# A change to a kernel

A Trainium2 kernel in Tile for eight cores. Each change is traced through the code before it is run; then its result is given, and at the end why.

## The inputs

From the reference program:

~~~python
D_MODEL = 1024
BATCH = 1
SEQ = 256
DEPTH = 2
ATTN_HEADS = 8
HEAD_DIM = 64
ATTN_WIDTH = ATTN_HEADS * HEAD_DIM
CONV_GROUPS = 8
CONV_WIDTH = D_MODEL - ATTN_WIDTH
CONV_KERNEL = 31
MIX_IN = 3 * ATTN_WIDTH + 2 * CONV_WIDTH
ROPE_THETA = 10000.0
MOBA_BLOCK = 256
MOBA_TOPK = 3
MOBA_Q_CHUNK = 32
PEER_HEADS = 8
PEER_NKEYS = 128
PEER_EXPERTS = PEER_NKEYS * PEER_NKEYS
PEER_QDIM = 256
PEER_HALF = PEER_QDIM // 2
PEER_TOPK = 16
PEER_TOK_CHUNK = 128
DEEPNORM_ALPHA = (2 * DEPTH) ** 0.25
DEEPNORM_BETA = (8 * DEPTH) ** -0.25
LN_EPS = 1e-5
kernel_name = "hymba_moba_conformer_peer_deepnorm"
_drawn_inputs = setup_float32
def setup_float32(seed: int = 0) -> dict:
    key = jax.random.key(0)
    ks = jax.random.split(key, 16)
    f32 = jnp.float32
    x = jax.random.normal(ks[0], (BATCH, SEQ, D_MODEL), f32)
    col_scale = jnp.concatenate([
        jnp.ones((2 * ATTN_WIDTH,), f32),
        jnp.full((ATTN_WIDTH,), DEEPNORM_BETA, f32),
        jnp.ones((2 * CONV_WIDTH,), f32)])
    w_in = jax.random.normal(ks[1], (DEPTH, D_MODEL, MIX_IN), f32) * D_MODEL ** -0.5 * col_scale
    conv_w = jax.random.normal(ks[2], (DEPTH, CONV_KERNEL, CONV_WIDTH), f32) * CONV_KERNEL ** -0.5
    conv_b = 0.01 * jax.random.normal(ks[3], (DEPTH, CONV_WIDTH), f32)
    conv_ln_g = 1.0 + 0.01 * jax.random.normal(ks[4], (DEPTH, CONV_WIDTH), f32)
    conv_ln_b = 0.01 * jax.random.normal(ks[5], (DEPTH, CONV_WIDTH), f32)
    w_out = jax.random.normal(ks[6], (DEPTH, D_MODEL, D_MODEL), f32) * D_MODEL ** -0.5 * DEEPNORM_BETA
    ln1_g = 1.0 + 0.01 * jax.random.normal(ks[7], (DEPTH, D_MODEL), f32)
    ln1_b = 0.01 * jax.random.normal(ks[8], (DEPTH, D_MODEL), f32)
    peer_wq = jax.random.normal(ks[9], (DEPTH, D_MODEL, PEER_HEADS * PEER_QDIM), f32) * D_MODEL ** -0.5
    peer_keys = jax.random.normal(ks[10], (DEPTH, PEER_HEADS, 2, PEER_NKEYS, PEER_HALF), f32) * PEER_HALF ** -0.5
    peer_u = jax.random.normal(ks[11], (DEPTH, PEER_EXPERTS, D_MODEL), f32) * D_MODEL ** -0.5
    peer_v = jax.random.normal(ks[12], (DEPTH, PEER_EXPERTS, D_MODEL), f32) * DEEPNORM_BETA
    ln2_g = 1.0 + 0.01 * jax.random.normal(ks[13], (DEPTH, D_MODEL), f32)
    ln2_b = 0.01 * jax.random.normal(ks[14], (DEPTH, D_MODEL), f32)
    return {"x": x, "w_in": w_in, "conv_w": conv_w, "conv_b": conv_b,
            "conv_ln_g": conv_ln_g, "conv_ln_b": conv_ln_b, "w_out": w_out,
            "ln1_g": ln1_g, "ln1_b": ln1_b, "peer_wq": peer_wq, "peer_keys": peer_keys,
            "peer_u": peer_u, "peer_v": peer_v, "ln2_g": ln2_g, "ln2_b": ln2_b}
def setup_float32(seed=0):
    import zlib
    import numpy as np
    out = dict(_drawn_inputs(seed))
    spreads = {}
    factors = {'conv_b': 2.841, 'conv_ln_g': 3.419, 'conv_ln_b': 3.476}
    for name, (base, spread) in spreads.items():
        noise = np.random.default_rng([zlib.crc32(name.encode()), seed]).standard_normal(out[name].shape)
        drawn = base * np.exp(spread * noise) if base else spread * noise
        out[name] = __import__('jax').numpy.asarray(drawn.astype(out[name].dtype))
    for name, factor in factors.items():
        out[name] = (out[name] * factor).astype(out[name].dtype)
    return out
def setup_inputs():
    return {k: jnp.asarray(v).astype(jnp.bfloat16) for k, v in setup_float32(0).items()}
~~~

## The kernel

This version passes the check below. Parts that the changes do not touch are left out, as marked.

~~~python
import contextlib
import numpy as np
import concourse.bass as bass
from concourse import mybir
from concourse.masks import make_causal_mask, make_identity
F32 = mybir.dt.float32
BF16 = mybir.dt.bfloat16
F16 = mybir.dt.float16
I32 = mybir.dt.int32
ALU = mybir.AluOpType
ACTF = mybir.ActivationFunctionType
AX = mybir.AxisListType
P = 128
NC = 8
T = 256
TL = 32
KD = 8
# ... lines 18 to 30 left out
def _rope_tables():
# ... lines 32 to 37 left out
    tab = np.zeros((P, 2, T), np.float32)
# ... lines 39 to 41 left out
def kernel(tc, ins, outs):
    nc = tc.nc
    V, S, G, PE, SP = nc.vector, nc.scalar, nc.gpsimd, nc.tensor, nc.sync
    out = outs[0]
    x_in = ins["x"]
    w_in, w_out = ins["w_in"], ins["w_out"]
    SYNC = mybir.DependencyInfo(mybir.DependencyClass.Sync, mybir.DependencyReason.DATA)
    es = contextlib.ExitStack()
    with es:
        pool = lambda name, bufs: es.enter_context(tc.sbuf_pool(name=name, bufs=bufs))
        cst = pool("cst", 1)
        xch = pool("xch", 1)
        wk = pool("wk", 1)
        wk2 = pool("wk2", 2)
# ... lines 56 to 78 stand in the diff
        vpid = V.partition_id()
        def load_win(l):
            w = wk.tile([P, KD, 576], BF16, name="w_in_t")
            src = w_in[l].rearrange("(k p) c -> p k c", p=P)
            def one(j, c0):
                return lambda: SP.dma_start(out=w[:, :, c0:c0 + 64], in_=src[:, :, bass.ds(pid * 64 + 512 * j, 64)])
            return w, [one(j, c0) for j, c0 in ((4, 384), (3, 256), (0, 0), (1, 64), (2, 512))]
        def prep_win(w, part):
            if part == 0:
                V.tensor_copy(out=w[:, :, 448:512], in_=w[:, :, 384:448])
                V.tensor_copy(out=w[:, :, 320:384], in_=w[:, :, 256:320])
                return
            src = w[:, :, 0:128].rearrange("p k (g h d) -> p k g h d", g=2, h=2)
            dst = w[:, :, 128:256].rearrange("p k (g h d) -> p k g h d", g=2, h=2)
            for h in range(2):
                for g in range(2):
                    V.tensor_copy(out=dst[:, :, g, h, :], in_=src[:, :, g, 1 - h, :])
# ... lines 96 to 106 stand in the diff
        S.preload_act_table_set("natural_log_exp_and_others")
        LQ = []
        def fill(n, inst=None):
            for i in range(n):
                if not LQ:
                    return
                d = LQ.pop(0)()
                if i == 0 and inst is not None:
# ... lines 115 to 124 stand in the diff
            ky_t[l] = ky = wk.tile([P, 2, P], BF16, name="ky")
            src = ins["peer_wq"][l].rearrange("(k p) c -> p k c", p=P)
            LQ.append(lambda: SP.dma_start(out=ky[:], in_=ins["peer_keys"][l, 0].rearrange("c k d -> k c d")))
            LQ.append(lambda: SP.dma_start(out=t[:, 0:4], in_=src[:, 0:4]))
            LQ.append(lambda: SP.dma_start(out=t[:, 4:8], in_=src[:, 4:8]))
        def q_u(l, a, b):
            def one(e):
                def f():
                    t = p_unat.tile([P, 1024], BF16, name="un")
                    us[l].append(t)
                    return SP.dma_start(out=t[:], in_=ins["peer_u"][l, e * P:(e + 1) * P, :])
                return f
            LQ.extend(one(e) for e in range(a, b))
        def q_v(l):
            def one(e):
                def f():
                    t = p_v.tile([P, 1024], BF16, name="vt")
                    vs[l].append(t)
                    return SP.dma_start(out=t[:], in_=ins["peer_v"][l, e * P:(e + 1) * P, :])
                return f
            LQ.extend(one(e) for e in range(16))
        ident = cst.tile([P, P], BF16, name="ident")
# ... lines 147 to 172 stand in the diff
                k = 2 * k2 + kk
                for a in range(2):
                    PE.transpose(tp[:, kk, a * P:(a + 1) * P], x_sb[:, a, k * P:(k + 1) * P], ident[:])
# ... lines 176 to 192 stand in the diff
        G.iota(iota_2[:], pattern=[[1, P], [0, 2]], base=0, channel_multiplier=0,
               allow_small_or_imprecise_dtypes=True)
        iota_i = cst.tile([P, 16, 16], BF16, name="iota_i")
        G.iota(iota_i[:], pattern=[[1, 16], [0, 16]], base=0, channel_multiplier=0,
               allow_small_or_imprecise_dtypes=True)
        blocks = ((0, 1, 0, 16, 0), (1, 16, 0, 1, 16), (1, 4, 1, 8, 31), (4, 8, 1, 3, 52))
        io = cst.tile([P, 60], I32, name="io")
        for a0, a1, b0, b1, o in blocks:
# ... lines 201 to 212 stand in the diff
        def bc_t(ap, n):
# ... lines 214 to 230 stand in the diff
            V.tensor_copy(out=hb[:], in_=h[:])
            st = ps.tile([P, 2, TL], F32, name="st", tag="ps")
            for k in range(KD):
# ... lines 234 to 253 stand in the diff
            sem_i[0] += 1
            inc = cc.remote_dma_broadcast_einops(dst, src, remote_sem=sem, **kw)
# ... lines 256 to 307 stand in the diff
                V.tensor_copy(out=xk[:, k:k + 4, :].rearrange("p k (r t) -> p k r t", r=NC),
                              in_=src[:, :, k:k + 4, :].rearrange("p r k t -> p k r t"))
            return xk
# ... lines 311 to 317 stand in the diff
            def proj(c0, n=P):
                t = ps.tile([P, T], F32, name="pj", tag="ps")
                for k in range(KD):
                    m = PE.matmul(t[:], lhsT=w[:, k, c0:c0 + n], rhs=xT[:, :, k, :], start=k == 0, stop=k == KD - 1)
                return t, m
            g_ps, m_g = proj(384)
            eg = wk.tile([P, T], F32, name="eg")
            S.activation(out=eg[:], in_=g_ps[:], func=ACTF.Exp, scale=-1.0)
# ... lines 326 to 332 stand in the diff
            qk_ps, _ = proj(0)
            r1 = wk.tile([P, T], F32, name="r1")
            V.tensor_tensor(out=r1[:], in0=qk_ps[:], in1=rope[:, 0, :], op=ALU.mult)
            sw_ps, _ = proj(128)
            cv = ps.tile([P, T], F32, name="cv", tag="ps")
            for j in range(16):
                m_cv = PE.matmul(cv[:], lhsT=D[:, j, :], rhs=U[:, 2 * j:2 * j + T], start=j == 0, stop=j == 15)
            if l == 1:
                fill(6, m_g)
            r2 = wk.tile([P, T], F32, name="r2")
            V.tensor_tensor(out=r2[:], in0=sw_ps[:], in1=rope[:, 1, :], op=ALU.mult)
            qk = wk.tile([P, T], BF16, name="qk")
            V.tensor_tensor(out=qk[:], in0=r1[:], in1=r2[:], op=ALU.add)
            kk_ = wk.tile([64, T], BF16, name="kk_")
            V.tensor_copy(out=kk_[:], in_=qk[64:128, :])
# ... lines 348 to 355 stand in the diff
                PE.matmul(s_ps[:, 0:n], lhsT=qk[0:64, a * P:(a + 1) * P], rhs=kk_[:, 0:n], start=True, stop=False)
                PE.matmul(s_ps[:, n - P:n], lhsT=ident[:], rhs=cmask[:], start=False, stop=True)
                nmx = wk2.tile([P, 1], F32, name="nmx")
                V.tensor_reduce(out=nmx[:], in_=s_ps[:, 0:n], axis=AX.X, op=ALU.max, negate=True)
                pe_ = wk2.tile([P, T], BF16, name="pe_")
                ssum = wk2.tile([P, 1], F32, name="ssum")
# ... lines 362 to 433 stand in the diff
                q_wq(1)
# ... lines 435 to 523 stand in the diff
                qT = wk2.tile([P, 3, 16], BF16, name="qT")
                V.tensor_copy(out=qT[:], in_=tq[:])
                qvs.append(qT[:].rearrange("p q (b t) -> p q b t", t=2))
                gsl.append(wk.tile([P, NC, 16, 16], BF16, name="gs", tag=f"gs{j}"))
            def onehots(j, c):
                shp = [P, 4, P, 2]
                io2 = iota_2[:].unsqueeze(1).to_broadcast(shp)
# ... lines 531 to 538 stand in the diff
                    for t in range(4):
                        b, u = 2 * hf + t // 2, t % 2
                        PE.matmul(gp[:, t, :], lhsT=ohb[:, b, :, u], rhs=oha[:, b, :, u], start=True, stop=True)
                    t0 = 8 * c + 4 * hf
# ... lines 543 to 590 stand in the diff
                    m = PE.matmul(yr[:, k, 16 * j:16 * j + 16], lhsT=yd[j][:, k * P:(k + 1) * P], rhs=selM[:],
                                  start=True, stop=True)
                    if k == 0:
                        fill(n, m)
# ... lines 595 to 615 stand in the diff
                    ot = ps.tile([TL, 4, P], BF16, name="ot", tag="ps")
# ... lines 617 to 621 stand in the diff
~~~

## The check

Each version is built for the chip and then run in the instruction-level simulator with its race detector on. The run must end, and the outputs must be finite and agree with the reference within bounds. A version can fail by a data race, a semaphore race, a deadlock, NaN or inf, wrong values, a read of memory that it has not written, or a refusal by the build. The simulator fills memory that was never written with NaN and refuses most reads of bytes that still belong to an earlier tile. Tile gives a tile its slot at its first write; tiles of one tag take their slots in the order in which the code first writes them, while other ready work may be reordered; a deadlock over slots is found when the kernel is built.

## Change 1, to the kernel above

~~~diff
--- before.py
+++ after.py
@@ -56,23 +56,21 @@
         p_unat = pool("unat", 4)
         p_uT = pool("uT", 16)
         p_v = pool("v", 16)
-        ps = es.enter_context(tc.psum_pool(name="ps", bufs=4))
-        psy = es.enter_context(tc.psum_pool(name="psy", bufs=4))
+        ps = es.enter_context(tc.psum_pool(name="ps", bufs=8))
         es.enter_context(tc.manual_schedule())
-        cvd = xch.tile([64, NC, TL], F16, name="cvd")
-        mx = xch.tile([P, NC, TL], F16, name="mx")
+        cvd = xch.tile([P, 4, TL], F16, name="cvd")
+        mxa = xch.tile([P, 4, TL], F16, name="mxa")
         x1d = xch.tile([P, NC, KD, TL], F16, name="x1d")
         tkd = [xch.tile([16, NC, 3, 16], BF16, name=f"tkd{j}") for j in range(2)]
         gd = [xch.tile([P, NC, 16, 16], BF16, name=f"gd{j}") for j in range(2)]
         yd = [xch.tile([P, 1024], BF16, name=f"yd{j}") for j in range(2)]
         x2d = xch.tile([P, NC, KD, TL], F16, name="x2d")
-        wo = xch.tile([P, NC, 1024], BF16, name="wo")
-        fin = wo[0:TL]
+        fin = xch.tile([P, NC, 256], BF16, name="fin")
+        wo = wk.tile([P, NC, 1024], BF16, name="wo")
         x_sb = wk.tile([P, 2, 1024], BF16, name="x_sb", tag="gs0")
         SP.dma_start(out=x_sb[:, 0, :], in_=x_in[0, 0:P, :])
         S.dma_start(out=x_sb[:, 1, :], in_=x_in[0, P:2 * P, :])
-        cprm = cst.tile([P, 2, 64], BF16, name="cprm")
-        V.memset(cprm[:], 0.0)
+        cprm = cst.tile([64, 2, 64], BF16, name="cprm")
         S.dma_start(out=cprm[0:62, 0, :], in_=ins["conv_w"].rearrange("l t c -> (l t) c"))
         S.dma_start(out=cprm[62:64, 0, :], in_=ins["conv_b"][:, :])
         pid = SP.partition_id()
@@ -96,11 +94,13 @@
         w0, wl = load_win(0)
         for f in wl:
             f()
-        prm = cst.tile([64, P], BF16, name="prm")
+        prm = cst.tile([80, P], BF16, name="prm")
         for i, n in enumerate(("ln1_g", "ln1_b", "ln2_g", "ln2_b")):
             S.dma_start(out=prm[16 * i:16 * i + 16, :], in_=ins[n].rearrange("l (k c) -> (l k) c", c=P))
-        S.dma_start(out=cprm[64:80, 0, :], in_=ins["conv_ln_g"].rearrange("l (r c) -> (l r) c", c=64))
-        S.dma_start(out=cprm[80:96, 0, :], in_=ins["conv_ln_b"].rearrange("l (r c) -> (l r) c", c=64))
+        for i, n in enumerate(("conv_ln_g", "conv_ln_b")):
+            for l in range(2):
+                S.dma_start(out=prm[64 + 8 * i + 4 * l:68 + 8 * i + 4 * l, :].rearrange("q (r p) -> q r p", p=16),
+                            in_=ins[n][l].rearrange("(r q p) -> q r p", r=NC, q=4))
         rope_d = nc.inline_tensor(_rope_tables(), name="rope_tab")
         rope = cst.tile([P, 2, T], F32, name="rope")
         S.dma_start(out=rope[:], in_=rope_d[:])
@@ -115,10 +115,11 @@
                     tc.add_manual_dep(d.ins, inst.ins.name, SYNC, reason="pace the prefetch")
         def q_wo(l):
             t = wo
-            def one(p0, c0, r):
+            def one(h, q):
                 return lambda: SP.dma_start(
-                    out=t[p0:p0 + 64, r:r + 2], in_=w_out[l, c0 + 64 * r:c0 + 64 * r + 128, :].rearrange("(r c) d -> c r d", c=64))
-            LQ.extend(one(p0, c0, r) for r in range(0, NC, 2) for p0, c0 in ((0, 512), (64, 0)))
+                    out=t[:, 4 * (1 - h) + q, :],
+                    in_=w_out[l, 512 * h:512 * h + 512, :].rearrange("(r q p) d -> q r p d", r=NC, q=4)[q])
+            LQ.extend(one(h, q) for h in (1, 0) for q in range(4))
         wq_t, ky_t, us, vs = {}, {}, {0: [], 1: []}, {0: [], 1: []}
         def q_wq(l):
             wq_t[l] = t = wk.tile([P, KD, T], BF16, name="wq")
@@ -147,26 +148,29 @@
         make_identity(nc, ident[:])
         cmask = cst.tile([P, P], BF16, name="cmask")
         make_causal_mask(nc, cmask[:], mask_val=-1e30)
-        V.tensor_copy(out=cprm[:, 1, :], in_=cprm[:, 0, :])
         i2 = cst.tile([P, P], BF16, name="i2")
-        V.tensor_copy(out=i2[:], in_=ident[:])
-        V.tensor_copy(out=i2[0:64, 64:128], in_=ident[0:64, 0:64])
-        V.tensor_copy(out=i2[64:128, 0:64], in_=ident[64:128, 64:128])
-        pt2 = ps.tile([P, 512], BF16, name="pt2", tag="ps")
-        PE.transpose(pt2[:, 0:P], cprm[:].rearrange("p d c -> p (d c)"), ident[:])
-        cpt = cst.tile([P, P], F32, name="cpt")
-        V.tensor_copy(out=cpt[:, 0:64], in_=pt2[:, 0:64])
+        G.tensor_copy(out=i2[:], in_=ident[:])
+        G.tensor_copy(out=i2[0:64, 64:128], in_=ident[0:64, 0:64])
+        G.tensor_copy(out=i2[64:128, 0:64], in_=ident[64:128, 64:128])
+        U = wk.tile([P, 30 + T], F16, name="U")
+        G.memset(U[:], 0.0)
+        cc = es.enter_context(tc.collective(
+            replica_groups=[list(range(8))],
+            shared_outs=[cvd[:], mxa[:], x1d[:], tkd[0][:], tkd[1][:], gd[0][:], gd[1][:],
+                         yd[0][:], yd[1][:], x2d[:], fin[:]], sems=20))
+        cpt = cst.tile([P, 64], F32, name="cpt")
         def build_D(l):
             w2 = cst.tile([P, 16], BF16, name=f"w2_{l}")
             V.memset(w2[:], 0.0)
             V.tensor_copy(out=w2[0:64, 0:16], in_=cpt[0:64, 31 * l:31 * l + 31:2])
             V.tensor_copy(out=w2[64:128, 0:15], in_=cpt[64:128, 31 * l + 1:31 * l + 31:2])
             D = cst.tile([P, 16, P], BF16, name="convD")
-            G.tensor_tensor(out=D[:], in0=i2[:].unsqueeze(1).to_broadcast([P, 16, P]),
-                            in1=w2[:].unsqueeze(2).to_broadcast([P, 16, P]), op=ALU.mult)
+            for eng, a, b in ((G, 0, 10), (V, 10, 16)) if l == 0 else ((G, 0, 16),):
+                eng.tensor_tensor(out=D[:, a:b], in0=i2[:].unsqueeze(1).to_broadcast([P, b - a, P]),
+                                  in1=w2[:, a:b].unsqueeze(2).to_broadcast([P, b - a, P]), op=ALU.mult)
             return D
-        D0 = build_D(0)
         xT0 = wk.tile([P, NC, KD, TL], BF16, name="xT0", tag="gs1")
+        V.tensor_copy(out=cprm[:, 1, :], in_=cprm[:, 0, :])
         for k2 in range(4):
             tp = ps.tile([P, 2, T], BF16, name="tpx", tag="ps")
             for kk in range(2):
@@ -176,17 +180,20 @@
             f = S.copy if k2 % 2 else V.tensor_copy
             f(out=xT0[:, :, 2 * k2:2 * k2 + 2, :].rearrange("p r k t -> p k r t"),
               in_=tp[:].rearrange("p k (r t) -> p k r t", r=NC))
+            if k2 == 0:
+                pt2 = ps.tile([P, 512], BF16, name="pt2", tag="ps")
+                PE.transpose(pt2[:, 0:64], cprm[:].rearrange("p d c -> p (d c)"), ident[0:64, 0:64])
+                V.tensor_copy(out=cpt[:], in_=pt2[:, 0:64])
+                D0 = build_D(0)
         prep_win(w0, 0)
         ones_d = cst.tile([P, P], BF16, name="ones_d")
         G.memset(ones_d[:], 1.0 / 1024.0)
-        ones_c = cst.tile([64, 64], BF16, name="ones_c")
+        ones_c = cst.tile([P, P], BF16, name="ones_c")
         G.memset(ones_c[:], 1.0 / 512.0)
         epst = cst.tile([P, 1], F32, name="epst")
         G.memset(epst[:], EPS)
         onet = cst.tile([P, 1], F32, name="onet")
         G.memset(onet[:], 1.0)
-        U = wk.tile([P, 30 + T], F16, name="U")
-        G.memset(U[:], 0.0)
         iota_k = cst.tile([P, P], I32, name="iota_k")
         G.iota(iota_k[:], pattern=[[1, P]], base=0, channel_multiplier=0)
         iota_2 = cst.tile([P, P, 2], BF16, name="iota_2")
@@ -201,12 +208,12 @@
             na, nb = a1 - a0, b1 - b0
             G.iota(io[:, o:o + na * nb], pattern=[[16, na], [1, nb]], base=16 * a0 + b0, channel_multiplier=0)
         selM = cst.tile([P, 16], BF16, name="selM")
-        lnp = cst.tile([P, 4, 2, KD], F32, name="lnp")
+        prt = cst.tile([P, 80], F32, name="prt")
+        lnp = prt[:, 0:64].rearrange("p (a l k) -> p a l k", a=4, l=2)
         def late_params():
             pt = ps.tile([P, 512], BF16, name="pt", tag="ps")
-            PE.transpose(pt[:, 0:64], prm[:], ident[0:64, 0:64])
-            V.tensor_copy(out=lnp[:].rearrange("p a l k -> p (a l k)"), in_=pt[:, 0:64])
-            V.tensor_copy(out=cpt[:, 64:128], in_=pt2[:, 64:128])
+            PE.transpose(pt[:, 0:80], prm[:], ident[0:80, 0:80])
+            V.tensor_copy(out=prt[:], in_=pt[:, 0:80])
             with nc.allow_low_precision("sums of one nonzero term"):
                 V.tensor_reduce(out=selM[:], in_=ident[:].rearrange("p (r t) -> p t r", r=NC), axis=AX.X, op=ALU.add)
         res = wk2.tile([P, KD, TL], F32, name="rn")
@@ -214,17 +221,23 @@
             return ap.unsqueeze(1).to_broadcast([ap.shape[0], n, TL])
         def bc_k(ap, n):
             return ap.unsqueeze(2).to_broadcast([ap.shape[0], n, TL])
-        def rstd(st, n, nm):
-            msq = wk.tile([n, TL], F32, name="msq" + nm)
-            S.activation(out=msq[:], in_=st[0:n, 0, :], func=ACTF.Square)
-            var = wk.tile([n, TL], F32, name="var" + nm)
-            V.tensor_tensor(out=var[:], in0=st[0:n, 1, :], in1=msq[:], op=ALU.subtract)
-            lv = wk.tile([n, TL], F32, name="lv" + nm)
-            S.activation(out=lv[:], in_=var[:], func=ACTF.Ln, bias=epst[0:n, 0:1])
-            rs = wk.tile([n, TL], F32, name="rs" + nm)
+        def norm(x, st, g, b, out_t, n, nm, mid=None, last=None):
+            xc = x[1]
+            msq = wk.tile([P, TL], F32, name="msq" + nm)
+            S.activation(out=msq[:], in_=st[:, 0, :], func=ACTF.Square)
+            V.tensor_tensor(out=xc[:], in0=x[0][:], in1=bc_t(st[:, 0, :], n), op=ALU.subtract)
+            var = wk.tile([P, TL], F32, name="var" + nm)
+            V.tensor_tensor(out=var[:], in0=st[:, 1, :], in1=msq[:], op=ALU.subtract)
+            V.tensor_tensor(out=xc[:], in0=xc[:], in1=bc_k(g, n), op=ALU.mult)
+            lv = wk.tile([P, TL], F32, name="lv" + nm)
+            S.activation(out=lv[:], in_=var[:], func=ACTF.Ln, bias=epst[:, 0:1])
+            rs = wk.tile([P, TL], F32, name="rs" + nm)
             S.activation(out=rs[:], in_=lv[:], func=ACTF.Exp, scale=-0.5)
-            return rs
-        def layernorm(h, l, which, dt):
+            if mid:
+                mid()
+            V.tensor_tensor(out=xc[:], in0=xc[:], in1=bc_t(rs[:], n), op=ALU.mult)
+            V.tensor_tensor(out=out_t[:], in0=xc[:], in1=bc_k(b, n), op=ALU.add)
+        def layernorm(h, l, which, dt, after_stats=None):
             sq = wk.tile([P, KD, TL], BF16, name="sq")
             S.activation(out=sq[:], in_=h[:], func=ACTF.Square)
             hb = wk.tile([P, KD, TL], BF16, name="hb")
@@ -234,20 +247,12 @@
                 PE.matmul(st[:, 0, :], lhsT=ones_d[:], rhs=hb[:, k, :], start=k == 0, stop=k == KD - 1)
             for k in range(KD):
                 PE.matmul(st[:, 1, :], lhsT=ones_d[:], rhs=sq[:, k, :], start=k == 0, stop=k == KD - 1)
-            rs = rstd(st, P, "d")
-            V.tensor_tensor(out=h[:], in0=h[:], in1=bc_t(st[:, 0, :], KD), op=ALU.subtract)
-            V.tensor_tensor(out=h[:], in0=h[:], in1=bc_k(lnp[:, 2 * which, l, :], KD), op=ALU.mult)
-            V.tensor_tensor(out=h[:], in0=h[:], in1=bc_t(rs[:], KD), op=ALU.mult)
             xb = wk.tile([P, KD, TL], dt, name="xb")
-            V.tensor_tensor(out=xb[:], in0=h[:], in1=bc_k(lnp[:, 2 * which + 1, l, :], KD), op=ALU.add)
+            norm((h, h), st, lnp[:, 2 * which, l, :], lnp[:, 2 * which + 1, l, :], xb, KD, "d")
             rn = wk2.tile([P, KD, TL], F32, name="rn")
             if not (l and which):
                 G.tensor_tensor(out=rn[:], in0=h[:], in1=bc_k(lnp[:, 2 * which + 1, l, :], KD), op=ALU.add)
             return xb, rn
-        cc = es.enter_context(tc.collective(
-            replica_groups=[list(range(8))],
-            shared_outs=[cvd[:], mx[:], x1d[:], tkd[0][:], tkd[1][:], gd[0][:], gd[1][:],
-                         yd[0][:], yd[1][:], x2d[:], wo[:]], sems=20))
         sem_i = [0]
         def exchange(dst, src, **kw):
             sem = cc.sems[sem_i[0]]
@@ -256,52 +261,63 @@
             cc.wait_inc(sem, inc, acquire=[dst])
         uTs = {0: [], 1: []}
         pend = []
-        def bg_evac():
-            for l, tp in pend:
+        def bgE(n=99):
+            while pend and n > 0:
+                l, tp = pend.pop(0)
+                n -= 1
                 uT = p_uT.tile([P, KD, P], BF16, name="uT")
                 S.copy(out=uT[:, 0:4, :], in_=tp[:, 0:4, :])
                 V.tensor_copy(out=uT[:, 4:8, :], in_=tp[:, 4:8, :])
                 uTs[l].append(uT)
-            pend.clear()
         done_u = {0: 0, 1: 0}
-        def bg(l, n):
-            bg_evac()
+        def bgT(l, n):
             for _ in range(n):
-                e = done_u[l]
-                if e >= 16 or l > 1:
+                e = done_u.get(l, 16)
+                if e >= 16:
                     return
                 done_u[l] += 1
                 while len(us[l]) <= e:
                     fill(1)
-                tp = psy.tile([P, KD, P], BF16, name="tpu", tag="yt")
+                tp = ps.tile([P, KD, P], BF16, name="tpu", tag="ps")
                 for k in range(KD):
                     PE.transpose(tp[:, k, :], us[l][e][:, k * P:(k + 1) * P], ident[:])
                 pend.append((l, tp))
         wfs = {}
-        def fold_a(l):
+        def fold_t(l):
             wq, ky = wq_t[l], ky_t[l]
-            kyT = wk.tile([P, 2, P], BF16, name="kyT")
-            tp = ps.tile([P, 2, P], BF16, name="tpk", tag="ps")
+            tpk = ps.tile([P, 2, P], BF16, name="tpk", tag="ps")
             for hf in range(2):
-                PE.transpose(tp[:, hf, :], ky[:, hf, :], ident[:])
-            V.tensor_copy(out=kyT[:], in_=tp[:])
-            wqT = wk.tile([P, 2, 1024], BF16, name="wqT")
+                PE.transpose(tpk[:, hf, :], ky[:, hf, :], ident[:])
+            tpq = []
             for hf in range(2):
                 tp = ps.tile([P, 1024], BF16, name="tpq", tag="ps")
                 for k in range(KD):
                     PE.transpose(tp[:, k * P:(k + 1) * P], wq[:, k, hf * P:(hf + 1) * P], ident[:])
-                S.copy(out=wqT[:, hf, 0:512], in_=tp[:, 0:512])
-                V.tensor_copy(out=wqT[:, hf, 512:1024], in_=tp[:, 512:1024])
+                tpq.append(tp)
+            return tpk, tpq
+        def fold_e(tpk, tpq):
+            kyT = wk.tile([P, 2, P], BF16, name="kyT")
+            wqT = wk.tile([P, 2, 1024], BF16, name="wqT")
+            for hf in range(2):
+                S.copy(out=wqT[:, hf, 0:512], in_=tpq[hf][:, 0:512])
+                V.tensor_copy(out=wqT[:, hf, 512:1024], in_=tpq[hf][:, 512:1024])
+                if hf == 0:
+                    V.tensor_copy(out=kyT[:], in_=tpk[:])
             return wqT, kyT
-        def fold_b(l, wqT, kyT):
-            wfs[l] = wf = wk.tile([P, KD, T], F16, name="wf")
+        def fold_m(wqT, kyT):
+            fps = []
             for k in range(0, KD, 2):
                 fp = ps.tile([P, 2, T], F32, name="fp", tag="ps")
                 for kk in range(2):
                     for hf in range(2):
                         PE.matmul(fp[:, kk, hf * P:(hf + 1) * P], lhsT=wqT[:, hf, (k + kk) * P:(k + kk + 1) * P],
                                   rhs=kyT[:, hf, :], start=True, stop=True)
-                (V.tensor_copy if k % 4 else S.copy)(out=wf[:, k:k + 2, :], in_=fp[:])
+                fps.append(fp)
+            return fps
+        def fold_w(l, fps):
+            wfs[l] = wf = wk.tile([P, KD, T], F16, name="wf")
+            for i, fp in enumerate(fps):
+                (V.tensor_copy if i % 2 else S.copy)(out=wf[:, 2 * i:2 * i + 2, :], in_=fp[:])
         def relay(src, dt):
             xk = wk.tile([P, KD, T], dt, name="xk")
             for k in range(0, KD, 4):
@@ -311,7 +327,7 @@
         w, D, xT = w0, D0, xT0
         q_wq(0)
         q_wo(0)
-        fill(5)
+        fill(7)
         q_u(0, 0, 16)
         for l in range(2):
             nl = l + 1
@@ -326,7 +342,8 @@
             S.activation(out=eg[:], in_=eg[:], func=ACTF.Ln, bias=onet[:, 0:1])
             S.activation(out=eg[:], in_=eg[:], func=ACTF.Exp, scale=-1.0)
             a_ps, _ = proj(256)
-            prep_win(w, 1)
+            if l == 0:
+                prep_win(w, 1)
             xk = relay(xT, BF16 if l == 0 else F16)
             V.tensor_tensor(out=U[0:64, 30:30 + T], in0=a_ps[0:64, :], in1=eg[0:64, :], op=ALU.mult)
             V.tensor_tensor(out=U[64:128, 29:29 + T], in0=a_ps[64:128, :], in1=eg[64:128, :], op=ALU.mult)
@@ -348,8 +365,8 @@
             mixc = wk.tile([64, NC, TL], F16, name="mixc")
             S.activation(out=mixc[:].rearrange("p s t -> p (s t)"), in_=cv[0:64, :], func=ACTF.Identity,
                          bias=cpt[0:64, 62 + l:63 + l])
-            exchange(cvd[:], mixc[:], rearrange="R p S c -> S p R c")
-            s_t, pe_t, ss_t, nm_t = [], [], [], []
+            exchange(cvd[:], mixc[:], rearrange="R (q p) S c -> S (R p) q c", sizes=dict(q=4, p=16))
+            pe_t, ss_t = [], []
             for a in range(2):
                 n = P * (a + 1)
                 s_ps = ps.tile([P, T], F32, name="s_ps", tag="ps")
@@ -362,72 +379,80 @@
                 S.activation(out=pe_[:, 0:n], in_=s_ps[:, 0:n], func=ACTF.Exp, bias=nmx[:, 0:1], accum_out=ssum[:, 0:1])
                 pe_t.append(pe_)
                 ss_t.append(ssum)
-            v_sb = wk.tile([P, 2, 2, 64], BF16, name="v_sb")
+            v_sb = wk.tile([P, 2, 64], BF16, name="v_sb")
             vp = ps.tile([P, 2, 64], F32, name="vps", tag="ps")
             for a in range(2):
                 for k in range(KD):
                     PE.matmul(vp[:, a, :], lhsT=xk[:, k, a * P:(a + 1) * P], rhs=w[:, k, 512:576],
                               start=k == 0, stop=k == KD - 1)
+            if l == 0:
+                late_params()
             ptps = ps.tile([P, 2, T], BF16, name="ptps", tag="ps")
             for a in range(2):
                 n = P * (a + 1)
                 rin = wk2.tile([P, 1], F32, name="rin")
                 V.reciprocal(out=rin[:], in_=ss_t[a][:])
                 V.tensor_scalar(out=pe_t[a][:, 0:n], in0=pe_t[a][:, 0:n], scalar1=rin[:, 0:1], scalar2=None, op0=ALU.mult)
+                if a == 0:
+                    V.tensor_copy(out=v_sb[:], in_=vp[:])
                 for b in range(a + 1):
                     PE.transpose(ptps[:, b, a * P:(a + 1) * P], pe_t[a][:, b * P:(b + 1) * P], ident[:])
-            V.tensor_copy(out=v_sb[:], in_=vp[:].unsqueeze(2).to_broadcast([P, 2, 2, 64]))
-            csq = wk.tile([64, NC, TL], BF16, name="csq")
+            csq = wk.tile([P, 4, TL], BF16, name="csq")
             S.activation(out=csq[:], in_=cvd[:], func=ACTF.Square)
             st = ps.tile([P, 2, TL], F32, name="stc", tag="ps")
-            for r in range(NC):
-                m_c = PE.matmul(st[0:64, 0, :], lhsT=ones_c[:], rhs=cvd[:, r, :], start=r == 0, stop=r == NC - 1)
-            fill(2 if l else 6, m_c)
-            for r in range(NC):
-                PE.matmul(st[0:64, 1, :], lhsT=ones_c[:], rhs=csq[:, r, :], start=r == 0, stop=r == NC - 1)
+            for r in range(4):
+                m_c = PE.matmul(st[:, 0, :], lhsT=ones_c[:], rhs=cvd[:, r, :], start=r == 0, stop=r == 3)
+                if r == 0:
+                    fill(2 if l else 6, m_c)
+            for r in range(4):
+                PE.matmul(st[:, 1, :], lhsT=ones_c[:], rhs=csq[:, r, :], start=r == 0, stop=r == 3)
             pT = wk.tile([P, 2, T], BF16, name="pT")
             V.tensor_copy(out=pT[:, 0, :], in_=ptps[:, 0, :])
             V.tensor_copy(out=pT[:, 1, P:T], in_=ptps[:, 1, P:T])
-            o_ps = ps.tile([P, T], F32, name="o_ps", tag="ps")
-            PE.matmul(o_ps[:, 0:T], lhsT=v_sb[:, 0].rearrange("p a c -> p (a c)"), rhs=pT[:, 0, :], start=True, stop=False)
-            PE.matmul(o_ps[:, P:T], lhsT=v_sb[:, 1].rearrange("p a c -> p (a c)"), rhs=pT[:, 1, P:T], start=False, stop=True)
-            if l == 0:
-                late_params()
-            cn = wk.tile([64, NC, TL], F32, name="cn", tag="r1")
-            rs = rstd(st, 64, "c")
-            V.tensor_tensor(out=cn[:], in0=cvd[:], in1=bc_t(st[0:64, 0, :], NC), op=ALU.subtract)
-            mixa = wk.tile([P, NC, TL], F16, name="mixa")
-            V.tensor_copy(out=mixa[64:128].rearrange("p s t -> p (s t)"), in_=o_ps[64:128, :])
-            exchange(mx[64:128], mixa[64:128], rearrange="R p S c -> S p R c")
-            if l == 0:
-                fold = fold_a(l)
-            V.tensor_tensor(out=cn[:], in0=cn[:], in1=bc_k(cpt[0:64, 64 + 8 * l:72 + 8 * l], NC), op=ALU.mult)
-            V.tensor_tensor(out=cn[:], in0=cn[:], in1=bc_t(rs[:], NC), op=ALU.mult)
-            V.tensor_tensor(out=cn[:], in0=cn[:], in1=bc_k(cpt[0:64, 80 + 8 * l:88 + 8 * l], NC), op=ALU.add)
-            ce = wk.tile([64, NC, TL], F32, name="ce", tag="r2")
+            o_ps = ps.tile([64, T], F32, name="o_ps", tag="ps")
+            PE.matmul(o_ps[:, 0:T], lhsT=v_sb[:, 0], rhs=pT[:, 0, :], start=True, stop=False)
+            PE.matmul(o_ps[:, P:T], lhsT=v_sb[:, 1], rhs=pT[:, 1, P:T], start=False, stop=True)
+            def send_attn():
+                mixa = wk.tile([64, NC, TL], F16, name="mixa")
+                V.tensor_copy(out=mixa[:].rearrange("p s t -> p (s t)"), in_=o_ps[:])
+                exchange(mxa[:], mixa[:], rearrange="R (q p) S c -> S (R p) q c", sizes=dict(q=4, p=16))
+            if l == 0:
+                fold = fold_t(0)
+            else:
+                bgT(1, 4)
+            cn = wk.tile([P, 4, TL], F32, name="cn")
+            mxc = wk.tile([P, 4, TL], F16, name="mxc")
+            norm((cvd, cn), st, prt[:, 64 + 4 * l:68 + 4 * l], prt[:, 72 + 4 * l:76 + 4 * l], cn, 4, "c", mid=send_attn)
+            ce = wk.tile([P, 4, TL], F32, name="ce")
             S.activation(out=ce[:], in_=cn[:], func=ACTF.Exp, scale=-1.0)
-            S.activation(out=ce[:], in_=ce[:], func=ACTF.Ln, bias=onet[0:64, 0:1])
+            S.activation(out=ce[:], in_=ce[:], func=ACTF.Ln, bias=onet[:, 0:1])
             S.activation(out=ce[:], in_=ce[:], func=ACTF.Exp, scale=-1.0)
-            if l == 0:
-                fold_b(l, *fold)
+            V.tensor_tensor(out=mxc[:], in0=cn[:], in1=ce[:], op=ALU.mult)
+            if l == 0:
                 V.tensor_copy(out=res[:], in_=xT0[:, bass.ds(vpid, 1), :, :].rearrange("p o k t -> p (o k) t"))
-            V.tensor_tensor(out=mx[0:64], in0=cn[:], in1=ce[:], op=ALU.mult)
-            bg(l, 2)
+                fold = fold_e(*fold)
+            else:
+                bgE(4)
             op = ps.tile([P, KD, TL], F32, name="op", tag="ps")
             for d in range(KD):
-                for r in range(NC):
-                    m_o = PE.matmul(op[:, d, :], lhsT=wo[:, r, d * P:(d + 1) * P], rhs=mx[:, r, :],
-                                    start=r == 0, stop=r == NC - 1)
-                    if d == 0 and r == 0:
+                for r in range(8):
+                    m_o = PE.matmul(op[:, d, :], lhsT=wo[:, r, d * P:(d + 1) * P],
+                                    rhs=mxc[:, r, :] if r < 4 else mxa[:, r - 4, :], start=r == 0, stop=r == 7)
+                    if d == 0 and r == 4:
                         fill(6, m_o)
-            bg(l, 0)
+            if l == 0:
+                fold = fold_m(*fold)
+            else:
+                bgT(1, 3)
             h = wk.tile([P, KD, TL], F32, name="h")
             V.scalar_tensor_tensor(out=h[:], in0=res[:], scalar=ALPHA, in1=op[:], op0=ALU.mult, op1=ALU.add)
             xb, res = layernorm(h, l, 0, F16)
             exchange(x1d[:], xb[:], repeat="R p k t -> S p R k t")
-            bg(l, 4)
-            if l == 0:
+            if l == 0:
+                fold_w(0, fold)
                 D = build_D(1)
+                bgT(0, 2)
+                bgE()
                 q_v(0)
                 w_n, wl = load_win(1)
                 LQ.extend(wl)
@@ -435,89 +460,114 @@
                 q_wo(1)
                 q_u(1, 0, 16)
                 q_v(1)
+            else:
+                bgE()
+                bgT(1, 16)
+                bgE()
             x1k = wk.tile([P, 2, KD, NC, 16], F16, name="x1k", tag="xk")
             sps = []
             for j in range(2):
-                r = V.tensor_copy(out=x1k[:, j].rearrange("p k r t -> p k r t"),
-                              in_=x1d[:].rearrange("p r k (j t) -> p j k r t", j=2)[:, j])
+                r = V.tensor_copy(out=x1k[:, j], in_=x1d[:].rearrange("p r k (j t) -> p j k r t", j=2)[:, j])
                 if j == 0:
-                    fill(9, r)
+                    fill(10, r)
                 sp = ps.tile([P, 2, P], F32, name="sp", tag="ps")
                 for k in range(KD):
                     PE.matmul(sp[:].rearrange("p h k -> p (h k)"), lhsT=x1k[:, j, k].rearrange("p r t -> p (r t)"),
                               rhs=wfs[l][:, k, :], start=k == 0, stop=k == KD - 1)
                 sps.append(sp)
-            bg(l, 4)
             H = wk.tile([P, 16, T], BF16, name="H")
-            def hpair(p):
-                while done_u[l] < 2 * p + 2 and done_u[l] < 16:
-                    bg(l, 2)
-                if len(uTs[l]) < 2 * p + 2:
-                    bg(l, 2)
-                hp = ps.tile([P, 2, T], F32, name="hp", tag="ps")
-                for ee in range(2):
-                    for k in range(KD):
-                        PE.matmul(hp[:, ee, :], lhsT=uTs[l][2 * p + ee][:, k, :], rhs=x1d[:, :, k, :],
-                                  start=k == 0, stop=k == KD - 1)
-                return lambda: S.activation(out=H[:, 2 * p:2 * p + 2, :], in_=hp[:], func=ACTF.Gelu)
+            hps = []
+            gelu_q = []
+            hold_gelu = [True]
+            def he(e):
+                if len(uTs[l]) <= e:
+                    bgT(l, 2 if done_u[l] <= e else 0)
+                    bgE()
+                if e % 2 == 0:
+                    hps.append(ps.tile([P, 2, T], F32, name="hp", tag="ps"))
+                hp = hps[-1]
+                for k in range(KD):
+                    PE.matmul(hp[:, e % 2, :], lhsT=uTs[l][e][:, k, :], rhs=x1d[:, :, k, :],
+                              start=k == 0, stop=k == KD - 1)
+                if e % 2:
+                    gelu_q.append((hp, e - 1))
+                if not hold_gelu[0]:
+                    flush_gelu()
+            def flush_gelu():
+                while gelu_q:
+                    hp, e = gelu_q.pop(0)
+                    S.activation(out=H[:, e:e + 2, :], in_=hp[:], func=ACTF.Gelu)
             def topk(j):
                 sk = wk2.tile([P, 2, P], F32, name="sk")
                 V.scalar_tensor_tensor(out=sk[:].bitcast(I32), in0=sps[j][:].bitcast(I32),
                                        scalar=-128, in1=iota_k[:].unsqueeze(1).to_broadcast([P, 2, P]),
                                        op0=ALU.bitwise_and, op1=ALU.bitwise_or)
+                yield
                 M = wk2.tile([P, 2, 16], F32, name="M")
                 sk2 = wk2.tile([P, 2, P], F32, name="sk2")
                 for c in range(2):
                     V.max(out=M[:, c, 0:8], in_=sk[:, c, :])
+                    yield
                 for c in range(2):
                     V.match_replace(out=sk2[:, c, :], in_to_replace=M[:, c, 0:8], in_values=sk[:, c, :], imm_value=NEG)
+                    yield
                 for c in range(2):
                     V.max(out=M[:, c, 8:16], in_=sk2[:, c, :])
+                    yield
+                cb = wk2.tile([P, 60], F32, name="cb")
+                for i, (a0, a1, b0, b1, o) in enumerate(blocks):
+                    na, nb = a1 - a0, b1 - b0
+                    V.tensor_tensor(out=cb[:, o:o + na * nb].rearrange("p (a b) -> p a b", a=na),
+                                    in0=M[:, 0, a0:a1].unsqueeze(2).to_broadcast([P, na, nb]),
+                                    in1=M[:, 1, b0:b1].unsqueeze(1).to_broadcast([P, na, nb]), op=ALU.add)
+                    yield
+                V.scalar_tensor_tensor(out=cb[:].bitcast(I32), in0=cb[:].bitcast(I32), scalar=-256,
+                                       in1=io[:], op0=ALU.bitwise_and, op1=ALU.bitwise_or)
+                yield
                 ti = wk2.tile([P, 2, 16], I32, name="ti")
                 V.tensor_scalar(out=ti[:], in0=M[:].bitcast(I32), scalar1=127, scalar2=None, op0=ALU.bitwise_and)
                 tibx = wk2.tile([P, 2, 16, 16], BF16, name="tibx")
                 G.tensor_copy(out=tibx[:], in_=ti[:].unsqueeze(3).to_broadcast([P, 2, 16, 16]))
-                cb = wk2.tile([P, 60], F32, name="cb")
-                for a0, a1, b0, b1, o in blocks:
-                    na, nb = a1 - a0, b1 - b0
-                    V.tensor_tensor(out=cb[:, o:o + na * nb].rearrange("p (a b) -> p a b", a=na),
-                                    in0=M[:, 0, a0:a1].unsqueeze(2).to_broadcast([P, na, nb]),
-                                    in1=M[:, 1, b0:b1].unsqueeze(1).to_broadcast([P, na, nb]), op=ALU.add)
-                V.scalar_tensor_tensor(out=cb[:].bitcast(I32), in0=cb[:].bitcast(I32), scalar=-256,
-                                       in1=io[:], op0=ALU.bitwise_and, op1=ALU.bitwise_or)
+                yield
                 B = wk2.tile([P, 16], F32, name="B")
                 cb2 = wk2.tile([P, 60], F32, name="cb2")
                 V.max(out=B[:, 0:8], in_=cb[:])
+                yield
                 V.match_replace(out=cb2[:], in_to_replace=B[:, 0:8], in_values=cb[:], imm_value=NEG)
-                V.max(out=B[:, 8:16], in_=cb2[:])
                 nb0 = wk2.tile([P, 1], F32, name="nb0")
                 V.tensor_scalar(out=nb0[:], in0=B[:, 0:1], scalar1=-1.0, scalar2=None, op0=ALU.mult)
+                yield
+                V.max(out=B[:, 8:16], in_=cb2[:])
+                yield
                 ge = wk2.tile([P, 16], F32, name="ge")
                 zs = wk2.tile([P, 1], F32, name="zs")
-                S.preload_act_table_set("natural_log_exp_and_others")
                 S.activation(out=ge[:], in_=B[:], func=ACTF.Exp, bias=nb0[:, 0:1], accum_out=zs[:, 0:1])
                 ab = wk2.tile([P, 2, 16], I32, name="ab")
                 V.tensor_scalar(out=ab[:, 0, :], in0=B[:].bitcast(I32), scalar1=4, scalar2=15,
                                 op0=ALU.logical_shift_right, op1=ALU.bitwise_and)
                 V.tensor_scalar(out=ab[:, 1, :], in0=B[:].bitcast(I32), scalar1=15, scalar2=None, op0=ALU.bitwise_and)
+                yield
                 abb = wk2.tile([P, 2, 16], BF16, name="abb")
                 V.tensor_copy(out=abb[:], in_=ab[:])
+                yield
                 eq = wk2.tile([P, 2, 16, 16], BF16, name="eq")
                 V.tensor_tensor(out=eq[:], in0=abb[:].unsqueeze(2).to_broadcast([P, 2, 16, 16]),
                                 in1=iota_i[:].unsqueeze(1).to_broadcast([P, 2, 16, 16]), op=ALU.is_equal)
+                yield
                 V.tensor_tensor(out=eq[:], in0=eq[:], in1=tibx[:], op=ALU.mult)
+                rz = wk2.tile([P, 1], F32, name="rz")
+                V.reciprocal(out=rz[:], in_=zs[:])
+                yield
                 tk = wk2.tile([P, 3, 16], BF16, name="tk")
+                V.tensor_scalar(out=tk[:, 2, :], in0=ge[:], scalar1=rz[:, 0:1], scalar2=None, op0=ALU.mult)
                 with nc.allow_low_precision("sums of one nonzero integer below 128"):
                     V.tensor_reduce(out=tk[:, 0:2, :], in_=eq[:].rearrange("p h i k -> p h k i"), axis=AX.X, op=ALU.add)
-                rz = wk2.tile([P, 1], F32, name="rz")
-                V.reciprocal(out=rz[:], in_=zs[:])
-                V.tensor_scalar(out=tk[:, 2, :], in0=ge[:], scalar1=rz[:, 0:1], scalar2=None, op0=ALU.mult)
                 exchange(tkd[j][:], tk[:], rearrange="R (S p) q k -> S p R q k")
             gsl, qvs = [], []
             def gather_tk(j):
                 tsrc = wk2.tile([16, 3, NC, 16], BF16, name="tsrc")
                 r = V.tensor_copy(out=tsrc[:], in_=tkd[j][:].rearrange("p r q k -> p q r k"))
-                fill(3, r)
+                fill((2, 4)[j], r)
                 tq = ps.tile([P, 3, 16], BF16, name="tq", tag="ps")
                 for q in range(3):
                     PE.transpose(tq[:, q, :], tsrc[:, q].rearrange("p r k -> p (r k)"), ident[0:16, 0:16])
@@ -531,8 +581,8 @@
                 bq = lambda q: qvs[j][:, q, 4 * c:4 * c + 4, :].unsqueeze(2).to_broadcast(shp)
                 ohb = wk2.tile([P, 4, P, 2], BF16, name="ohb")
                 oha = wk2.tile([P, 4, P, 2], BF16, name="oha")
+                V.tensor_tensor(out=oha[:], in0=io2, in1=bq(0), op=ALU.is_equal)
                 V.tensor_tensor(out=ohb[:], in0=io2, in1=bq(1), op=ALU.is_equal)
-                V.tensor_tensor(out=oha[:], in0=io2, in1=bq(0), op=ALU.is_equal)
                 V.tensor_tensor(out=oha[:], in0=oha[:], in1=bq(2), op=ALU.mult)
                 for hf in range(2):
                     gp = ps.tile([P, 4, P], F32, name="gp", tag="ps")
@@ -543,48 +593,59 @@
                     S.copy(out=gsl[j][:, :, :, t0:t0 + 4].rearrange("p s i t -> p t (s i)"), in_=gp[:])
             def send_g(j):
                 exchange(gd[j][:], gsl[j][:], rearrange="R p S i t -> S p R i t")
-            ge0 = hpair(0)
-            ge0()
-            ge1 = hpair(1)
-            ge1()
-            g2 = hpair(2)
-            topk(0)
-            g2()
-            hpair(3)()
-            g4 = hpair(4)
-            topk(1)
-            g4()
+            t0, t1 = topk(0), topk(1)
+            for _ in range(7):
+                next(t0)
+            for _ in t0:
+                next(t1)
+            for _ in t1:
+                pass
+            for e in range(7):
+                he(e)
+            hold_gelu[0] = False
             gather_tk(0)
+            flush_gelu()
+            he(7)
+            he(8)
             onehots(0, 0)
-            hpair(5)()
+            he(9)
             onehots(0, 1)
             send_g(0)
-            hpair(6)()
+            he(10)
+            he(11)
             gather_tk(1)
+            he(12)
             onehots(1, 0)
-            hpair(7)()
+            he(13)
             onehots(1, 1)
             send_g(1)
-            yr = ps.tile([P, KD, TL], F32, name="yr", tag="ps")
-            def ymm(j):
+            he(14)
+            he(15)
+            ghs = []
+            for j in range(2):
                 gh = wk.tile([P, 16, P], BF16, name="gh", tag=("wqT", "xk")[j])
-                yp = [psy.tile([P, 512], F32, name="yp", tag="yt") for _ in range(2)]
                 for q in range(4):
                     v = V.tensor_tensor(
                         out=gh[:, 4 * q:4 * q + 4, :].rearrange("p i (r t) -> p i r t", r=NC),
                         in0=H[:, 4 * q:4 * q + 4, :].rearrange("p i (r j t) -> p i r j t", r=NC, j=2)[:, :, :, j],
                         in1=gd[j][:, :, 4 * q:4 * q + 4, :].rearrange("p r i t -> p i r t"), op=ALU.mult)
-                    if q == 0:
-                        fill((2, 8)[j], v)
-                    for e in range(4 * q, 4 * q + 4):
-                        while len(vs[l]) <= e:
-                            fill(1)
-                        for hf in range(2):
-                            PE.matmul(yp[hf][:], lhsT=gh[:, e, :], rhs=vs[l][e][:, 512 * hf:512 * hf + 512],
-                                      start=e == 0, stop=e == 15)
+                    if q == 0 and j == 1:
+                        fill(16, v)
+                ghs.append(gh)
+            def ymm(j):
+                gh = ghs[j]
+                yp = [ps.tile([P, 512], F32, name="yp", tag="ps") for _ in range(2)]
+                order = [(e, hf) for e in range(16) for hf in range(2)] if j == 0 else [(e, hf) for hf in range(2) for e in range(16)]
                 ys = wk2.tile([P, 1024], BF16, name="ys")
-                S.copy(out=ys[:, 0:512], in_=yp[0][:])
-                V.tensor_copy(out=ys[:, 512:1024], in_=yp[1][:])
+                for e, hf in order:
+                    while len(vs[l]) <= e:
+                        fill(1)
+                    PE.matmul(yp[hf][:], lhsT=gh[:, e, :], rhs=vs[l][e][:, 512 * hf:512 * hf + 512],
+                              start=e == 0, stop=e == 15)
+                    if e == 15:
+                        o = 512 * hf
+                        S.copy(out=ys[:, o:o + 256], in_=yp[hf][:, 0:256])
+                        V.tensor_copy(out=ys[:, o + 256:o + 512], in_=yp[hf][:, 256:512])
                 exchange(yd[j][:], ys[:], rearrange="R (S p) c -> S (R p) c")
             def ysum(j, n):
                 for k in range(KD):
@@ -595,21 +656,26 @@
             ymm(0)
             S.preload_act_table_set("natural_log_exp_and_others")
             ymm(1)
-            ysum(0, 6)
-            if l == 0:
-                fold = fold_a(1)
-                bg(nl, 1)
+            yr = ps.tile([P, KD, TL], F32, name="yr", tag="ps")
+            ysum(0, 8)
+            if l == 0:
+                while LQ and len(LQ) > 40:
+                    fill(1)
+                prep_win(w_n, 0)
+                prep_win(w_n, 1)
+                fold = fold_t(1)
+                fold = fold_e(*fold)
+                fold = fold_m(*fold)
             ysum(1, 4)
             h = wk.tile([P, KD, TL], F32, name="h")
             V.scalar_tensor_tensor(out=h[:], in0=res[:], scalar=ALPHA, in1=yr[:], op0=ALU.mult, op1=ALU.add)
             xb, res = layernorm(h, l, 1, BF16 if l else F16)
             if l == 0:
                 exchange(x2d[:], xb[:], repeat="R p k t -> S p R k t")
-                fold_b(1, *fold)
-                bg(nl, 3)
+                bgT(1, 4)
+                fold_w(1, fold)
                 xT, w = x2d, w_n
-                prep_win(w, 0)
-                bg(nl, 2)
+                bgE()
             else:
                 of = wk.tile([TL, 1024], BF16, name="of")
                 for i in range(2):
@@ -617,5 +683,7 @@
                     for k in range(4):
                         PE.transpose(ot[:, k, :], xb[:, 4 * i + k, :], ident[:])
                     (S.copy if i else V.tensor_copy)(out=of[:, 512 * i:512 * i + 512], in_=ot[:].rearrange("p k c -> p (k c)"))
-                exchange(fin, of[:], repeat="R p c -> S p R c")
-                SP.dma_start(out=out[0].rearrange("(r t) d -> t r d", r=NC), in_=fin)
+                exchange(fin[:], of[:], repeat="R p (a c) -> S (a p) R c", sizes=dict(a=4))
+                ov = out[0].rearrange("(r t) (a c) -> a t r c", r=NC, a=4)
+                for a in range(4):
+                    (SP, S)[a % 2].dma_start(out=ov[a], in_=fin[TL * a:TL * a + TL])
~~~

### Trace

1. Hunks in order.
 - PSUM: `ps` goes from 4 to 8 slots and `psy` goes. `cvd` becomes [128,4,32], `mxa` is new, `fin` gets its own 4 KiB per partition, and `wo` moves to `wk`.
 - `cprm` becomes [64,2,64] without its memset; `prm` becomes [80,128] with conv LN rows 64–79; `q_wo` is re-laid out.
 - `i2` moves to G and `U` is zeroed earlier, the collective is opened earlier, `build_D` is split between G and V, and `pt2` moves into the x-transpose loop.
 - `lnp` becomes a view of `prt`; `norm` replaces `rstd`; `bg` becomes `bgT`/`bgE`; the fold has four parts.
 - The exchanges of `mixc`, `mixa` and `of` use new layouts with `sizes`.
 - `topk` becomes a generator, `hpair` becomes `he` with held Gelus, both `gh` come before `ymm`, and prefetch counts change. The output leaves by four DMAs.

2. Is `cprm` fully written without its memset? Rows 0:62 and 62:64 of plane 0 come by DMA, and plane 1 by `V.tensor_copy(out=cprm[:, 1, :]...`, which precedes the transpose. Input [64,128] with `ident[0:64, 0:64]` gives `pt2[:, 0:64]`. `cpt` needs columns 0..63 (31·l+30 ≤ 61, 62+l ≤ 63). Every byte read has a writer.

3. Channel maps. `mixc` partition q·16+p on rank R lands at partition 16R+p, slot q, so the channel is 64R+16q+p.
 - LN rows: `"(r q p) -> q r p"` goes into row 64+8i+4l+q, column 16r+p. After the transpose, `prt[16r+p, 64+8i+4l+q]` is that channel. Gains are read at 64+4l and biases at 72+4l, which is i=0 and i=1.
 - `wo`: h=1 gives rows 512.. in slots 0–3, paired with `mxc`; h=0 gives slots 4–7, paired with `mxa[:, r - 4]`. The partition order is (r p). The out operand is [128,1024] and the in operand [8,16,1024]: equal element count and order. The Trainium skill does not say how the builder treats the rank difference.
 - `ones_c` at 1/512 sums 128 partitions × 4 slots = 512 channels, giving the mean on all partitions.
 - `lnp`: row 16a+8l+k matches `"p (a l k)"`.
 - `fin`: partition 32a+t, [r, c=256]; `ov[a]` is [t, r, c]. The maps agree.

4. Could a peer's second write to a shared buffer meet a local read?
 - A peer sends layer 1's `cvd` only after `x2d` from every core. This core's `x2d` depends on `norm`, `csq` and the first `stc` group, which are all the reads of `cvd`.
 - `mxa` is read by `op`, which feeds `x1d`. `tkd` feeds `gd`, `gd` feeds `yd`, and `yd` feeds `x2d`. `fin` is written once and no longer aliases `wo`.
 - The count is 10 exchanges per layer, 20 in all, against `sems=20`; each semaphore is used once.

5. PSUM slots, 8 in total: is there a point where eight live tiles have their readers later?
 - At `fold_t(0)`: stc, o_ps, tpk and two tpq make 5. In layer 1, stc, o_ps and 4 tpu make 6.
 - At `fold_m`: op plus 4 fp is 5; LN's st comes after op is read, so it is 5 again.
 - `he(0..6)`: the `topk` reads of `sps` are already issued. Four hp are held, at e=6 two tpu are added before the fourth hp, and later tq. At most 6.
 - End of layer 0: yr plus 4 fp is 5; st comes after yr is read, so it is 5 again. Then st is read, and `bgT(1, 4)` makes 4 fp + 4 tpu = 8. The eighth fits exactly, and `fold_w(1, fold)` and `bgE()` drain them.
 - Layer 1, `bgT(1, 3)`: op + 3 tpu, then st after op is read. After `bgE()`, `bgT(1, 16)` takes the remaining 5. All fit.

6. The load queue. `fill(7)` takes 3 of wq/ky and 4 of wo, leaving wo4+u16.
 - `m_c` takes wo4, u0–1. `m_o` takes u2–7; `un` has 4 slots, so u4–5 wait for `bgT(0, 2)` and u6–7 for the transposes in `he(2)`, after `x1d`.
 - Would that block the `x1d` exchange if it were on SP? The issuing engine is not printed. In the passing code, layer 1's `fill(6, m_g)` queued u6–u11 with six tiles transposed, so u10 waited for u6, whose transpose followed the matmuls on `cvd`. An exchange queued behind it on SP would already have hung there. So exchanges do not wait behind these loads.
 - The list then has u8–15, v16, w5, wq3, wo8, u16, v16 = 72. `fill(10, r)` leaves 62, the gathers' 2 and 4 leave 56, `fill(16, v)` leaves 40: v, w and wq(1) are all issued. `ysum(0, 8)` issues wo8, leaving 32; `while LQ and len(LQ) > 40` does nothing. `prep_win(w_n, ..)` and `fold_t(1)` thus have their data issued.
 - `ysum(1, 4)` issues u0–3 for layer 1, which `bgT(1, 4)` transposes. In layer 1, 6 issue u4–9, 2 issue u10–11, and `m_o` issues u12–15 and v0–1. With the four of u0–3, `bgT(1, 4)`, then 3, then 5 gives 16 transposes in PE order, releasing each `un` slot in turn. Then 10+2+2 finish v15.

7. `topk` generators: yields are 1+2+2+2 = 7, then 4, 1, 1, 1, 1, 1, 1, 1, 1, 1 = 20. After seven `next(t0)`, 13 yields remain, so `next(t1)` runs 13 times out of 20 with no StopIteration. `t0` then ends with its exchange before `t1`. Two-slot `wk2` tags hold j=0 and j=1. `ti` still reads `M` unchanged; `ge` follows both halves of `B`.

8. `he` and Gelu: at e=6 the fourth `hp` has only half its data, and `gelu_q` holds 0, 2, 4. `flush_gelu()` emits those, and `he(7)` emits 6. The second half's `start` clears bits of a bank whose first group has finished, so the finished data stays: the Trainium skill's PSUM page says that only bits are cleared.

9. `norm`: each V op takes at most one PSUM input. `st` is read by S (Square) and V (subtract) in one bank, and `yp[hf]` likewise by S and V halves; as one tile, its same-bank pairs are serialised. With `x=(h, h)`, `h` holds the scaled value before bias, so `rn` stays right. `mid` emits `send_attn` on every core.

10. Shared tags: `gh` j=0 on `wqT` follows `fold_m(0)`'s reads and precedes `fold_e(1)`. `gh` j=1 on `xk` follows the `sps` matmuls. `xT0` (`gs1`) is last read by `res`, before `gs`. `convD` for layer 1 follows layer 0's convolution. Operands are in SBUF where G is used. SBUF growth is mainly `fin`'s 4 KiB; the visible large tiles come to about 190 KiB of roughly 208, an estimate only.

11. No fault has been found. The riskiest access is the eighth PSUM tile in `bgT(1, 4)`, closed by the earlier reads of `yr` and `st` and by `fold_w(1, fold)` after it. Residual doubt sits on builder acceptance of `sizes` and of the `q_wo` shapes. The forecast is a pass.

Verdict before the run: it passes the check (chance of passing: 77 in 100).

### Result

The version passed the check.

## Why change 1 passed

A near version read memory that it had not written, or went out of bounds:

~~~text
concourse.bass_interp.WorkerFailure: Worker process crashed during simulation: 1 (exit code 1), 2 (exit code 1), 3 (exit code 1), 4 (exit code 1), 5 (exit code 1), 6 (exit code 1), 7 (exit code 1), 8 (exit code 1)
Worker 1 raised RuntimeError: Attempt to read data for sbuf tensor w_in_t_625 (id: 94) accessed memory that's potentially conflicting with
- w_in_t_142 (line 79, id: 20)
(The other workers' errors are in this exception's `raised`, and on stderr.)
~~~

From that version to this one:

~~~diff
--- before.py
+++ after.py
@@ -631,5 +631,5 @@
                         in1=gd[j][:, :, 4 * q:4 * q + 4, :].rearrange("p r i t -> p i r t"), op=ALU.mult)
                     if q == 0 and j == 1:
-                        fill(8, v)
+                        fill(16, v)
                 ghs.append(gh)
             def ymm(j):
@@ -656,11 +656,12 @@
             ymm(0)
             S.preload_act_table_set("natural_log_exp_and_others")
-            if l == 0:
-                prep_win(w_n, 0)
-                prep_win(w_n, 1)
             ymm(1)
             yr = ps.tile([P, KD, TL], F32, name="yr", tag="ps")
             ysum(0, 8)
             if l == 0:
+                while LQ and len(LQ) > 40:
+                    fill(1)
+                prep_win(w_n, 0)
+                prep_win(w_n, 1)
                 fold = fold_t(1)
                 fold = fold_e(*fold)
~~~

The place that breaks most easily is the early read of layer 1's weights. `wk` has one slot per tag, so `w_n` takes over layer 0's slot at its first write, and the loads that should write it first wait in `LQ`. A `prep_win(w_n, ...)` traced before the loads are popped has no writer to depend on.

At `x1k` in layer 0 the list holds 72 loads: u 8, v 16, w 5, wq 3, wo 8, u 16, v 16. `fill(10, r)` and the gathers' 2 and 4 leave 56.

- Near version: `fill(8, v)` leaves 48, so u 8 and v 16 are gone and none of the five w loads is issued. `prep_win(w_n, 0)` before `ymm(1)` therefore makes the tile's first write with a copy whose source, columns 384:448, nothing has written. The message fits: `w_in_t_625` is read over `w_in_t_142`, and line 79 is the `wk.tile` call in `load_win`, which runs once per layer, so the earlier one is layer 0's tile.
- This version: `fill(16, v)` leaves 40, so w 5 and wq 3 are issued, and `prep_win` now follows `ysum(0, 8)`, which pops the 8 wo loads. `while LQ and len(LQ) > 40` finds 32 and does nothing.

By count either the larger fill or the later place would suffice; each alone is not run. The rule comes from the message and the check's statement: most reads, `prep_win`'s copies among them, need a write traced before them. In the kernel before the change `prep_win(w, 0)` stood after the `x2d` exchange, with the loads already issued.

On a chip. No chip run of this version is shown, and a pass in the simulator leaves that open.

The trace in hindsight. The forecast was right. Step 6 decided it: its recount 72, 62, 56, 40, 32 holds, and it states that w and wq(1) are all issued before `prep_win(w_n, ..)` and `fold_t(1)`.

Step 11 nevertheless names the eighth PSUM tile in `bgT(1, 4)` as the riskiest access, whereas the near version broke at the `w_n` read. Step 10's space figure is an estimate. The pass settles the open doubts about `sizes` and the rank difference in `q_wo`.

To carry over. When a prefetch is a list of deferred loads, and a read of a prefetched tile moves earlier or a fill count changes, recount the pops traced before that read and confirm that the tile's own loads are among them.
